# A change to a kernel

A Trainium2 kernel in raw Bass. Each change is traced through the code before it is run; then its result is given, and at the end why.

## The inputs

From the reference program:

~~~python
D_MODEL = 1024
BATCH = 1
SEQ = 512
DEPTH = 2
MEM_LEN = 256
Q_BLOCK = 128
NSA_Q_BLOCK = 32
N_BUCKETS = 32
MAX_DISTANCE = 128
RMS_EPS = 1e-6
ROPE_THETA = 10000.0
NEG_INF = -1e30
D_FF = 2816
A_HEADS = 8
A_KV = 2
A_GRP = A_HEADS // A_KV
A_DH = 64
CMP_LEN = 32
CMP_STRIDE = 16
SLC_LEN = 64
SLC_TOP = 16
WIN = 512
FORCE_BONUS = 1e3
B_HEADS = 8
B_DH = 64
IDX_HEADS = 8
IDX_DH = 32
IDX_TOPK_MAX = 256
C_HEADS = 8
C_Q_RANK = 256
C_KV_RANK = 128
C_DN = 64
C_DR = 32
C_DV = 64
D_HEADS = 4
D_DH = 64
D_DV = 128
X_HEADS = 4
X_DH = 128
N_BIAS_HEADS = A_HEADS + B_HEADS + D_HEADS
EV_SIZES = (A_HEADS * A_DH, 6 * A_KV * A_DH, 3 * A_HEADS,
            B_HEADS * B_DH, B_DH, B_DH, IDX_HEADS * IDX_DH, IDX_DH, IDX_HEADS)
EV_IN = sum(EV_SIZES)
EV_OUT = A_HEADS * A_DH + B_HEADS * B_DH
OD_SIZES = (C_Q_RANK, C_KV_RANK, C_DR, D_HEADS * 2 * D_DH, D_HEADS * 2 * D_DH, D_HEADS * D_DV)
OD_IN = sum(OD_SIZES)
OD_OUT = C_HEADS * C_DV + D_HEADS * D_DV
~~~

The reference program's inputs, by name, type and shape:

~~~text
x: float32 [1, 512, 1024]
mem: float32 [1, 256, 1024]
rel_bias_table: float32 [32, 20]
norm_pre: float32 [2, 4, 1024]
norm_post: float32 [2, 4, 1024]
mem_norm: float32 [2, 1024]
ffn_wg: float32 [2, 2, 1024, 2816]
ffn_wu: float32 [2, 2, 1024, 2816]
ffn_wd: float32 [2, 2, 2816, 1024]
ev_w_in: float32 [1, 1024, 2240]
ev_cmp_pe: float32 [1, 2, 32, 64]
ev_cmp_w: float32 [1, 2, 32, 64, 64]
ev_w_out: float32 [1, 1024, 1024]
od_w_in: float32 [1, 1024, 1952]
od_q_norm: float32 [1, 256]
od_kv_norm: float32 [1, 128]
od_w_uq: float32 [1, 256, 768]
od_w_ukv: float32 [1, 128, 1024]
od_lambda: float32 [1, 4, 64]
od_subln: float32 [1, 128]
od_w_out: float32 [1, 1024, 1024]
xa_wq: float32 [2, 1024, 512]
xa_wkv: float32 [2, 1024, 1024]
xa_wo: float32 [2, 512, 1024]
~~~

## The kernel

This version passes the check below. Parts that the changes do not touch are left out, as marked.

~~~python
import math
import numpy as np
import concourse.bass as bass
from concourse import mybir
F32, F32R, BF16, I32 = mybir.dt.float32, mybir.dt.float32r, mybir.dt.bfloat16, mybir.dt.int32
ACT, ALU, AXIS = mybir.ActivationFunctionType, mybir.AluOpType, mybir.AxisListType
P = 128
D, T, MEM, DFF, DEPTH = 1024, 512, 256, 2816, 2
KC = D // P
NT = T // P
MT = MEM // P
FC = DFF // P
BUCKETS, MAX_DIST = 32, 128
A_HEADS, B_HEADS, C_HEADS, D_HEADS, X_HEADS = 8, 8, 8, 4, 4
# ... lines 15 to 24 left out
LINE = T + P - 1
# ... lines 26 to 29 left out
HALF = (slice(0, T // 2), slice(T // 2, T))
# ... lines 31 to 33 left out
HALVED = {1: (7,), 3: (4, 5, 6, 7), 4: (7,), 5: (7,), 7: (4, 5, 6, 7), 8: (7,)}
# ... lines 35 to 94 left out
def build(nc, a):
    UNIT, CHUNK, N_UNITS = plan()
# ... lines 97 to 119 left out
    sq = [keep.put(f"sq{j}", [P, T], F32) for j in range(2)]
    sq_sum = keep.put("sq_sum", [P, T], F32)
# ... lines 122 to 173 left out
    score = [ev[:, VG, :], sq[0][:], sq_sum[:]]
# ... lines 175 to 207 left out
    mem_sq = [m.put(f"mem_sq{j}", [P, MEM], F32) for j in range(2)]
    mem_sum = m.put("mem_sum", [P, MEM], F32)
    xq = m.put("x_q", [P, X_HEADS, T], F32)
    xkv = m.put("x_kv", [P, 2 * X_HEADS, MEM], F32)
    xv = m.put("x_v", [P, X_HEADS, MT, P], F32)
    x_bufs = attention_buffers(m, "x")
    x_y = m.put("x_y", [P, KC, T], F32)
    m = Region(at_var)
    onehot = m.put("onehot", [BUCKETS + 1, LINE + 1], F32)
    table = m.put("table", [BUCKETS + 1, BIAS_HEADS], F32)
    lines = m.put("lines", [BIAS_HEADS, LINE + 1], F32)
    lam_in = m.put("lam_in", [P, 4, DH], F32)
    lam_pr = m.put("lam_pr", [P, 2, DH], F32)
    lines_dram = nc.dram_tensor("bias_lines", [BIAS_HEADS, LINE + 1], F32, kind="Internal").ap()
    line_rows = nc.dram_tensor("bias_line_rows", [BIAS_HEADS, P, LINE + 1], F32, kind="Internal").ap()
    bank = [nc.alloc_psum_tensor(f"bank{b}", [P, 512], F32) for b in range(8)]
    B_STAT, B_RT = 4, 5
    B_T, B_O = (6, 7), (3, 4)
    B_STEP = (6, 7)
    B_SPARE = 7
    scaled_y = [bank[6][:, h] for h in HALF]
    hi_copy = bank[7][:, HALF[0]].bitcast(F32R)
    hi_whole = bank[B_STAT][:].bitcast(F32R)
    r_half = (bank[B_RT][:, HALF[0]], bank[B_STAT][:, HALF[1]])
    def bank_of(name, c, half=0):
        kind = name.rstrip("0123")
        if kind in ("up", "ev_in", "od_in") and c == R:
            return B_SPARE
        if kind == "od_in" and c >= OD_FIRST:
            return (c + 1) % 2
        if kind == "down" and c == KC - 1 and half == 1:
            c -= 1
        return (CHUNK[name] + c) % R
    SQ_SLOTS = [t[:, h] for h in HALF for t in (step[0], step[1], sq[0], sq[1])]
    def sq_slot(i):
        half, c = divmod(i, KC)
        return sq_sum[:, HALF[half]] if c == 0 else SQ_SLOTS[(c - 1 + 7 * half) % 8]
    def pre_square(c):
# ... lines 246 to 251 stand in the diff
    sems = {}
    def sem(name):
        sems.setdefault(name, nc.alloc_semaphore(name))
        return sems[name]
    raw_loaded = [sem(f"raw_loaded{j}") for j in range(R)]
    slot_taken = sem("slot_taken")
    hi_split = sem("hi_split")
    split_done = sem("split_done")
    unit_done = sem("unit_done")
    chunk_out = sem("chunk_out")
    silu_done = sem("silu_done")
    prod_done = sem("prod_done")
    act_hi_done = sem("act_hi_done")
    act_done = sem("act_done")
    sq_done = sem("sq_done")
    sq_added = sem("sq_added")
    pre_added = sem("pre_added")
    stat_done = sem("stat_done")
    rsqrt_done = sem("rsqrt_done")
    r_turned = sem("r_turned")
    r_copied = sem("r_copied")
    x_done = sem("x_done")
    hi_copied = sem("hi_copied")
    half_done = sem("half_done")
    half_copied = sem("half_copied")
    last_sq = sem("last_sq")
    hi_done = sem("hi_done")
    lo_done = sem("lo_done")
    dve_done = sem("dve_done")
    turned = sem("turned")
    rows_done = sem("rows_done")
    mask_done = sem("mask_done")
    krope_done = sem("krope_done")
    krope_in = sem("krope_in")
    k_hi_done = sem("k_hi_done")
    k_lo_pool = sem("k_lo_pool")
    q_hi_done = sem("q_hi_done")
# ... lines 289 to 321 left out
    mla_ready = sem("mla_ready")
    diff_out = sem("diff_out")
    sub_sq = sem("sub_sq")
    sub_turned = sem("sub_turned")
    sub_normed = sem("sub_normed")
    sub_hi = sem("sub_hi")
    sub_lo = sem("sub_lo")
    const_in = sem("const_in")
    gains_in = sem("gains_in")
    first_hi = sem("first_hi")
    x_in = [sem(f"x_in{c}") for c in range(KC)]
    start_in = sem("start_in")
    lines_out = sem("lines_out")
    aux_in = sem("aux_in")
    out_done = sem("out_done")
    ones_set = sem("ones_set")
    tail_gained = sem("tail_gained")
    tail_turned = sem("tail_turned")
    tail_r = sem("tail_r")
    tail_mult = sem("tail_mult")
    tail_x = sem("tail_x")
    AUX = {"ev": 48, "mem0": 64, "od": 96, "mem1": 112}
    SQ = {}
    n_sq = n_stat = n_rs = n_rt = n_cp = 0
    for kind, k in [("pre", 0), ("post", 1), ("pre", 1), ("mem", 0), ("post", 2), ("pre", 2), ("post", 3), ("pre", 3),
                    ("post", 4), ("pre", 4), ("post", 5), ("pre", 5), ("cq", 0), ("ckv", 0), ("sub", 0), ("mem", 1),
                    ("post", 6), ("pre", 6), ("post", 7), ("pre", 7), ("post", 8)]:
        SQ[kind, k] = dict(sq=n_sq, stat=n_stat, rs=n_rs, rt=n_rt, cp=n_cp)
        halved = kind in ("pre", "post") and k in HALVED
        pieces = (1 + (kind == "post")) if halved else 1
        n_sq += {"cq": 2, "ckv": 1, "sub": 0}.get(kind, 8)
        n_sq += (KC if kind == "pre" else len(HALVED[k]) - 1) if halved else 0
        n_stat += pieces
        n_rs += pieces
        n_rt += pieces * (kind != "sub")
        n_cp += kind in ("pre", "mem")
    ADD, n_add = {}, 0
    for kind, k in [("post", 1), ("mem", 0), ("post", 2), ("post", 3), ("post", 4), ("post", 5), ("mem", 1), ("post", 6),
# ... lines 360 to 365 stand in the diff
    HALF0 = {s: sum((1 if len(HALVED[k]) == 1 else 6) for k in range(1, s) if k in HALVED) for s in range(9)}
    LAST0 = {s: sum(1 for k in range(1, s) if k in HALVED) for s in range(9)}
    COPIED0 = {s: sum(len(HALVED[k]) for k in range(1, s) if k in HALVED) for s in range(9)}
    SPLIT, n_split = {}, 0
    for name, k in [("pre0", 8), ("pre1", 16), ("ev_o", 8), ("mem0", 8), ("pre2", 8), ("xo0", 4), ("pre3", 16),
                    ("pre4", 16), ("pre5", 16), ("cq", 2), ("ckv", 1), ("od_o", C_HEADS // 2), ("mem1", 8), ("pre6", 8),
                    ("xo1", 4), ("pre7", 16)]:
        SPLIT[name] = n_split
        n_split += k
    TURN, n_turn = {}, 1
    for name, k in [("vg", 1), ("ev_v", 2), ("xv0", 4), ("dv", 4), ("xv1", 4)]:
        TURN[name] = n_turn
        n_turn += k
    V_ROWS = {"vg": 2, "ev_v": 3, "xv0": 12, "dv": 16, "xv1": 20}
    ev_heads = [h for f in range(A_HEADS // 2) for h in (f, f + 4)] + list(range(A_HEADS, A_HEADS + B_HEADS))
    STRIPS = {0: (ev_heads, ev_strip, [sem(f"ev_strip_in{j}") for j in range(4)], 2),
              2: (list(range(A_HEADS + B_HEADS, BIAS_HEADS)), od_strip, [sem(f"od_strip_in{j}") for j in range(3)], 1)}
    EV_POS = {h: k for k, h in enumerate(ev_heads)}
    def kind_of(job):
        phase, (kind, h, i) = job
        w = P * (i + 1)
        q = slice(P * i, P * i + P)
        off = T - P - P * i
        s = dict(blocks=i + 1, rows=P, w=w, mask=None, k_lo=None, scale=-DH ** -0.5)
        s.update(sums=None, opens=True, closes=True, turns=True)
        if kind.startswith("diff"):
            e = int(kind[-1])
            s.update(q=od[64 * e:64 * e + DH, DQ + h, q], k=od[64 * e:64 * e + DH, DK + h, 0:w], strip=h,
                     v=[dv[:, h, j, :] for j in range(i + 1)], parts=[(0, w, od_strip[h % 3][:, off:off + w], None)],
                     out=(h, slice(0, P), q), turns=e > 0, sums=diff_sum[:, 0, NT * h + i:NT * h + i + 1])
        else:
            s.update(q=xq[:, h, q], k=xkv[:, h, :], scale=-P ** -0.5, w=MEM, blocks=MT,
                     v=[xv[:, h, j, :] for j in range(MT)], parts=[(0, MEM, zero[:, 0:1].to_broadcast([P, MEM]), None)],
                     out=(h, slice(0, P), q), strip=None)
        return s
    MEM_SHARES = (range(0, 1), range(1, 3), range(3, 8))
    LAST_UNITS = {"down": 3 * KC, "ev_out": KC, "od_out": KC, "xo": KC // 2}
    OUT_KEY = ["ev_o", "xo0", None, "od_o", "xo1"]
# ... lines 404 to 416 left out
        if kind in ("slc", "win"):
# ... lines 418 to 438 left out
        for n, (kind, f, short) in enumerate(names):
# ... lines 440 to 504 left out
    with nc.Block() as block:
        @block.sync
        def _(sp):
            def load(j, src, cols):
                sp.dma_start(raw[j][:, 0:cols], src).then_inc(raw_loaded[j], 16)
            def load_x(c):
                sp.dma_start(x[:, c, :], a["x"][:, c, :]).then_inc(x_in[c], 16)
            def stream(u0, n, source, first=0, cols=KC * P):
                for k in range(first, n):
# ... lines 514 to 525 left out
            def ffn(f):
                first = 0
                if f == 0:
# ... lines 529 to 534 left out
                    first = R
                stream(UNIT[f"up{f}"], 2 * FC, lambda k: a["w_up"][f, k], first)
# ... lines 537 to 558 left out
            for half, t in enumerate(HALF):
# ... lines 560 to 566 left out
        def _(pool):
# ... lines 568 to 594 left out
            def units(u0, n, first=0):
                for k in range(first, n):
# ... lines 597 to 605 left out
            def pre_norm(s):
                for c in range(1, KC):
                    pool.wait_ge(sq_done, SQ["pre", s]["sq"] + c + 1)
                    if c > 1:
                        pool.wait_ge(pre_added, PRE_ADD[s] + c - 1)
                    pool.tensor_tensor(sq_sum[:], sq_sum[:], pre_square(c), ALU.add).then_inc(pre_added, 1)
            def pre_norm_halves(s):
                n = PRE_ADD[s]
                for half, last in enumerate((KC - 1, POOL_LAST)):
                    total = sq_sum[:, HALF[half]]
                    for c in range(1, last + 1):
                        pool.wait_ge(sq_done, SQ["pre", s]["sq"] + KC * half + c + 1)
# ... lines 618 to 621 left out
            def projection(name, n, s):
                for k in range(R):
                    straight(UNIT[name] + k)
                if s in HALVED:
# ... lines 626 to 636 left out
            def q_parts(k0, k1):
# ... lines 638 to 640 left out
                for k in range(k0, k1):
                    src, hi, lo = q_head(k)
# ... lines 643 to 651 left out
                    pool.tensor_scalar(hi, src, 1.0, 0.0, ALU.mult, ALU.add).then_inc(q_hi_done, 1)
                    pool.wait_ge(q_hi_done, k + 1)
                    pool.tensor_tensor(lo, src, hi.bitcast(F32), ALU.subtract).then_inc(q_lo_done, 1)
# ... lines 655 to 751 left out
            for half, t in enumerate(HALF):
# ... lines 753 to 755 left out
                    pool.wait_ge(tail_r, half + 1)
                    pool.tensor_tensor(y_ffn[:, c, t], y_ffn[:, c, t], r_sb[:, t], ALU.mult).then_inc(tail_mult, 1)
                    pool.wait_ge(tail_mult, k + 1)
                    pool.tensor_tensor(x[:, c, t], x[:, c, t], y_ffn[:, c, t], ALU.add).then_inc(tail_x, 1)
        @block.tensor
        def _(pe):
            def product(b, j, tile, hi, lo, first, last, n=T, at=0):
                w, out = slice(P * tile, P * tile + P), bank[b][:, at:at + n]
                pe.matmul(out, w_hi[j][:, w], hi, start=first, stop=False)
                pe.matmul(out, w_hi[j][:, w], lo, start=False, stop=False)
                return pe.matmul(out, w_lo[j][:, w], hi, start=False, stop=last)
            def chunk_of_unit(u, c, j, b, hi, lo, n=T):
                pe.wait_ge(split_done, u + 1)
                pe.wait_ge(chunk_out, c - R + 1)
                for k in range(KC):
                    mm = product(b, j, k, hi[:, k, 0:n], lo[:, k, 0:n], k == 0, k == KC - 1, n)
                mm.then_inc(unit_done, 1)
            def chunks(name, n, first, hi, lo, cols=T):
                u0, c0 = UNIT[name], CHUNK[name]
                for k in range(first, n):
                    if (n - k) % R == 0:
                        break
                    chunk_of_unit(u0 + k, c0 + k, (u0 + k) % R, (c0 + k) % R, hi, lo, cols)
                else:
                    return
                with pe.Fori(0, (n - k) // R) as i:
                    for b in range(R):
                        chunk_of_unit(R * i + u0 + k + b, R * i + c0 + k + b, (u0 + k + b) % R, (c0 + k + b) % R,
                                      hi, lo, cols)
            def sums(src, tiles, first, last):
                for i in range(tiles):
                    mm = pe.matmul(bank[B_STAT][:, i:i + 1], src[:, P * i:P * i + P], ones[:],
                                   start=first and i == 0, stop=last, skip_group_check=True)
                return mm
            def turn_r(key, tiles):
                pe.wait_ge(rsqrt_done, SQ[key]["rs"] + 1)
                for i in range(tiles):
                    mm = pe.transpose(bank[B_RT][:, P * i:P * i + P], rs[:, 3, i:i + 1].to_broadcast([P, P]), ident[:])
# ... lines 794 to 807 stand in the diff
                mm.then_inc(stat_done, 1)
            def turn_half(s, half):
                pe.wait_ge(rsqrt_done, SQ["post", s]["rs"] + half + 1)
                for i in (2 * half, 2 * half + 1):
                    mm = pe.transpose(r_half[half][:, P * (i % 2):P * (i % 2) + P], rs[:, 3, i:i + 1].to_broadcast([P, P]),
                                      ident[:])
                mm.then_inc(r_turned, 1)
                if s == 8:
                    for i in (2 * half, 2 * half + 1):
                        mm = pe.transpose(bank[B_SPARE][:, P * i:P * i + P], rs[:, 3, i:i + 1].to_broadcast([P, P]), ident[:])
                    mm.then_inc(tail_turned, 1)
            def post_norm(s, fill=None):
                key = ("post", s)
                if fill:
                    fill(0)
                pe.wait_ge(sq_added, ADD[key] + 6)
                sums(sq_sum, NT, True, False)
                pe.wait_ge(sq_done, SQ[key]["sq"] + KC)
                sums(sq[1], NT, False, True).then_inc(stat_done, 1)
                if fill:
                    fill(1)
                turn_r(key, NT)
            def spare_unit(name):
                u, c0 = UNIT[name] + R, CHUNK[name]
                pe.wait_ge(split_done, u + 1)
                pe.wait_ge(chunk_out, c0)
                for c in range(KC):
                    mm = product(bank_of(name, R), u % R, c, h_hi[:, c, :], h_lo[:, c, :], c == 0, c == KC - 1)
                mm.then_inc(unit_done, 1)
            def pre_norm(s, name):
                key, u0, c0 = ("pre", s), UNIT[name], CHUNK[name]
                for t in range(2 * KC + LAG[-1]):
                    for k in range(R):
                        i = t - LAG[k]
                        if not 0 <= i < 2 * KC:
                            continue
                        half, c = divmod(i, KC)
                        if k == 0:
                            pe.wait_ge(hi_done, SPLIT[f"pre{s}"] + i + 1)
                            pe.wait_ge(lo_done, SPLIT[f"pre{s}"] + i + 1)
                        if i == 0:
                            pe.wait_ge(split_done, u0 + k + 1)
                            pe.wait_ge(chunk_out, c0 if len(HALVED[s]) == 1 and k >= 2 else c0 - R + k + 1)
                        mm = product((c0 + k) % R, (u0 + k) % R, c, h_hi[:, c, HALF[half]], h_lo[:, c, HALF[half]],
# ... lines 852 to 858 left out
                    if t == 2 * KC:
                        pe.wait_ge(pre_added, PRE_ADD[s + 1])
                        sums(sq_sum, NT, True, False)
                        pe.wait_ge(sq_done, SQ[key]["sq"] + 2 * KC)
# ... lines 863 to 869 left out
            def pre_norm_by_halves(s, name):
                key, u0, c0 = ("pre", s), UNIT[name], CHUNK[name]
                for half in range(2):
                    for k in range(R):
# ... lines 874 to 880 left out
                        if half:
                            mm.then_inc(unit_done, 1)
                            if k == 1:
                                pe.wait_ge(pre_added, PRE_ADD[s + 1])
                                sums(sq_sum, NT, True, True).then_inc(stat_done, 1)
                            if k == 2:
                                turn_r(key, NT)
            def first_pre_norm():
                for t in range(KC + FIRST_LAG[-1]):
# ... lines 890 to 901 left out
                    if t == FIRST_SUMS:
                        pe.wait_ge(pre_added, 7)
                        sums(sq_sum, NT, True, True).then_inc(stat_done, 1)
# ... lines 905 to 909 left out
            def ffn(s, f):
# ... lines 911 to 929 left out
                for half, t in enumerate(HALF):
# ... lines 931 to 948 left out
            def turn_rows(key, k, src, tiles, to=None):
                n = TURN[key] + k
                to = B_T[n % 2] if to is None else to
                for i in range(tiles):
                    mm = pe.transpose(bank[to][:, P * i:P * i + P], src[:, P * i:P * i + P], ident[:])
# ... lines 954 to 1015 left out
            def quad_attention(phase, hooks={}):
# ... lines 1017 to 1064 left out
                def turn(s):
# ... lines 1066 to 1068 left out
                    for b, jobs in enumerate(g["banks"]):
# ... lines 1070 to 1077 left out
                        for job in jobs:
                            pe.wait_ge(job_scaled, g["scaled0"] + g["jobs"].index(job) + 1)
                            for k in range(job["i"] + 1):
                                to, frm = job["bank_cols"].start + P * k, job["cols"].start + P * k
                                mm = pe.transpose(out[:, to:to + P], g["set"][:, frm:frm + P], ident[:])
                        mm.then_inc(bank_turned, 1)
                def output(s):
                    g = groups[s]
                    to = bank[B_O[g["f"] % 2]]
# ... lines 1087 to 1090 left out
                    if g["kind"] == "cmp":
                        pe.wait_ge(bank_copied[0], g["copied0"][0] + 1)
                        for i in range(NT):
                            mm = pe.matmul(to[:, P * i:P * i + P], (vc, vc_odd)[i % 2][:],
# ... lines 1095 to 1098 left out
                    for at in (0, 2):
# ... lines 1100 to 1106 left out
                        for k in range(last + 1):
                            for job in pair:
                                frm = job["cols"].start + P * k
                                mm = pe.matmul(to[job["rows"], job["tok"]], job["v"][k], g["probT"][:, frm:frm + P],
# ... lines 1111 to 1124 left out
            def out_projection(name, s, mem, heads, order):
# ... lines 1126 to 1134 left out
                for k in range(1, KC):
                    if k == R + 1:
                        key = ("mem", mem)
                        pe.wait_ge(sq_added, ADD[key] + 7)
# ... lines 1139 to 1155 left out
            def even_mixer(s):
# ... lines 1157 to 1167 left out
                def index_logits(n):
                    i, first = 1 + n // 2, 4 * (n % 2)
                    if n:
                        pe.wait_ge(relu_done, 4 * n)
                    for j in range(4):
                        e = slice(IDX_DH * j, IDX_DH * j + IDX_DH)
                        pe.matmul(bank[4 + j][:, 0:P * (i + 1)], ev[e, IQ + first // 4, P * i:P * i + P],
# ... lines 1175 to 1186 left out
                for k, src in enumerate((VS, VW)):
                    pe.wait_ge(chunk_out, c0 + src + 1)
                    turn_rows("ev_v", k, ev[:, src, :], NT)
# ... lines 1190 to 1203 left out
            def cross(s, n):
# ... lines 1205 to 1222 left out
                for half, t in enumerate(HALF):
# ... lines 1224 to 1236 left out
            def odd_mixer(s):
                pre_norm(s, "od_in")
                c0 = CHUNK["od_in"]
                pe.wait_ge(sq_done, SQ["cq", 0]["sq"] + 2)
                sums(sq[0], NT, True, False)
                sums(sq[1], NT, False, True).then_inc(stat_done, 1)
# ... lines 1243 to 1245 left out
                pe.wait_ge(sq_done, SQ["ckv", 0]["sq"] + 1)
                sums(sq[0], NT, True, True).then_inc(stat_done, 1)
# ... lines 1248 to 1299 left out
                pe.wait_ge(rsqrt_done, SQ["sub", 0]["rs"] + 1)
# ... lines 1301 to 1332 left out
        def _(act):
            def pre_norm_parts(s):
                def square(c):
                    act.activation(pre_square(c), x[:, c, :], ACT.Square).then_inc(sq_done, 1)
# ... lines 1337 to 1341 left out
                    act.activation(hi_whole, x[:, c, :], ACT.Copy, scale=gains[:, g:g + 1]).then_inc(hi_copied, 1)
                    act.activation(h_hi[:, c, :], x[:, c, :], ACT.Copy, scale=gains[:, g:g + 1]).then_inc(hi_done, 1)
                    square(c)
            def first_norm_parts():
                for c in range(KC):
                    copy = bank[(B_STAT, B_RT)[c % 2]]
                    act.wait_ge(x_in[c], 16)
                    if c >= 2:
                        act.wait_ge(lo_done, c - 1)
                    g = G_PRE + c
                    act.activation(copy[:].bitcast(F32R), x[:, c, :], ACT.Copy, scale=gains[:, g:g + 1]).then_inc(first_hi, 1)
                    act.activation(h_hi[:, c, :], x[:, c, :], ACT.Copy, scale=gains[:, g:g + 1]).then_inc(hi_done, 1)
                for c in range(KC):
                    if c in (1, 2):
                        act.wait_ge(lo_done, KC if c == 1 else KC - 1)
                    if c >= 3:
                        act.wait_ge(pre_added, c - 2)
                    act.activation((bank[(B_STAT, B_RT)[c % 2]] if c else sq_sum)[:], x[:, c, :], ACT.Square).then_inc(sq_done, 1)
            def pre_norm_halves(s, name, y):
                def square(i):
                    half, c = divmod(i, KC)
                    if i == 5:
                        act.wait_ge(stat_done, SQ["post", s]["stat"] + 2)
                    if half and c >= 2:
                        act.wait_ge(pre_added, PRE_ADD[s] + c - 1)
                    act.activation(sq_slot(i), x[:, c, HALF[half]], ACT.Square).then_inc(sq_done, 1)
                for i in range(2 * KC):
                    half, c = divmod(i, KC)
                    t, g = HALF[half], G_PRE + KC * s + c
                    if i == (3 if len(HALVED[s]) == 1 else 1):
                        last_square(s, name, KC - 1)
                    if i == (4 if len(HALVED[s]) == 1 else 2):
                        last_copy(name, y, KC - 1)
                    act.wait_ge(x_done, X0[s] + i + 1)
                    act.activation(hi_copy, x[:, c, t], ACT.Copy, scale=gains[:, g:g + 1]).then_inc(hi_copied, 1)
                    act.activation(h_hi[:, c, t], x[:, c, t], ACT.Copy, scale=gains[:, g:g + 1]).then_inc(hi_done, 1)
                    square(i)
                pre_norm_r(s)
# ... lines 1380 to 1386 stand in the diff
                if c % 2:
# ... lines 1388 to 1394 stand in the diff
                last_square(s, name, c)
                last_copy(name, y, c)
            def pre_norm_r(s):
                act.wait_ge(r_turned, SQ["pre", s]["rt"] + 1)
                act.activation(r_sb[:], bank[B_RT][:], ACT.Copy).then_inc(r_copied, 1)
            def pre_norm(s):
                pre_norm_parts(s)
                pre_norm_r(s)
            def squares(s, name, y, n0=0, n1=KC):
                key = ("post", s)
                last_unit = UNIT[name] + LAST_UNITS[name.rstrip("0123")]
                for c in range(n0, n1):
                    src = y[:, c, :]
                    if c == KC - 1:
                        act.wait_ge(unit_done, last_unit)
                        src = bank[(CHUNK[name] + c) % R][:]
                    else:
                        act.wait_ge(chunk_out, CHUNK[name] + c + 1)
                    if c >= 3:
                        act.wait_ge(sq_added, ADD[key] + c - 2)
                    act.activation(post_square(c), src, ACT.Square).then_inc(sq_done, 1)
            def halved_squares(s, name, y):
                first = HALVED[s][0]
                squares(s, name, y, 0, first)
                for c in HALVED[s]:
                    if c in (6, 7):
                        act.wait_ge(sq_added, ADD["post", s] + (c - 4 if first == 4 else 5))
                    first_half(s, name, y, c)
                for c in HALVED[s][:-1]:
                    last_half(s, name, y, c)
                if s == 8:
                    for c in TAIL_POOL:
                        g = G_POST + KC * (s - 1) + c
                        act.activation(y[:, c, :], y[:, c, :], ACT.Copy, scale=gains[:, g:g + 1]).then_inc(tail_gained, 1)
                    act.wait_ge(tail_turned, 1)
                    act.activation(r_sb[:, HALF[0]], bank[B_SPARE][:, HALF[0]], ACT.Copy).then_inc(tail_r, 1)
                    last_half(s, name, y, KC - 1)
                    act.wait_ge(tail_turned, 2)
                    act.activation(r_sb[:, HALF[1]], bank[B_SPARE][:, HALF[1]], ACT.Copy).then_inc(tail_r, 1)
            def ffn(s, f, before=None):
                if s:
                    pre_norm_halves(s, *before)
                c0 = CHUNK[f"up{f}"]
                with act.Fori(0, FC // 2) as i:
                    for p in range(2):
                        act.wait_ge(chunk_out, 4 * i + c0 + 2 * p + 1)
                        act.activation(gate[p][:], gate[p][:], ACT.Silu).then_inc(silu_done, 1)
                halved_squares(s + 1, f"down{f}", y_ffn)
            def copy_rows(key, k, dst, tiles, frm=None):
                n = TURN[key] + k
                act.wait_ge(turned, n + 1)
                src = bank[B_T[n % 2] if frm is None else frm][:, 0:P * tiles].rearrange("p (i t) -> p i t", i=tiles)
                act.activation(dst, src, ACT.Copy).then_inc(rows_done, 1)
            def load_strip(phase, k):
                heads, bufs, strip_in, _ = STRIPS[phase]
                src = bass.AP(line_rows.tensor, P * (LINE + 1) * heads[k] + P - 1, [[LINE, P], [1, T]])
                act.dma_start(bufs[k % len(bufs)][:], src).then_inc(strip_in[k % len(bufs)], 16)
            def first_strips(phase):
                for k in range(len(STRIPS[phase][1])):
                    load_strip(phase, k)
            def attention(phase, hooks={}, early={}):
                infos, j0 = INFO[phase], JOB0[phase]
                logits, _, probTs = BUFS[phase]
                if phase in STRIPS:
                    heads, bufs, _, size = STRIPS[phase]
                def exp(s):
                    j, info = j0 + s, infos[s]
                    act.wait_ge(logit_done, j + 1)
# ... lines 1463 to 1486 left out
                def output_leaves(s):
                    f = infos[s]["out"][0]
                    act.wait_ge(pv_done, infos[s]["turn"] + 1)
                    src = bank[B_O[f % 2]]
                    if phase == 2:
                        act.activation(diff_o[:, f, :], src[:], ACT.Copy).then_inc(diff_out, 1)
                        act.activation(diff_sq[:, f, :], src[:], ACT.Square).then_inc(sub_sq, 1)
                    else:
                        act.activation(h_hi[:, f, :], src[:], ACT.Copy).then_inc(hi_done, 1)
# ... lines 1496 to 1506 left out
            def quad_attention(phase, hooks={}):
# ... lines 1508 to 1518 left out
                def copy(s, b):
# ... lines 1520 to 1523 left out
                    if g["kind"] == "cmp":
                        to, w = cmp_probT[:], NT * P // 2
                    else:
                        jobs = g["banks"][b]
                        to, w = g["probT"][:, jobs[0]["cols"].start:jobs[-1]["cols"].stop], jobs[-1]["bank_cols"].stop
                    act.activation(to, bank[QB_TURN[b]][:, 0:w], ACT.Copy).then_inc(bank_copied[b], 1)
                def strips(s):
                    first = groups[s]["strip"] - 1
                    for k in range(first + 2, first + 4):
# ... lines 1533 to 1562 left out
            def memory(n, split_key):
# ... lines 1564 to 1566 left out
                for c in range(KC):
                    g = G_MEM + KC * n + c
                    act.activation(mem_hi[:, c, :], mem_sb[:, c, :], ACT.Copy, scale=gains[:, g:g + 1]).then_inc(hi_done, 1)
                    if c >= 3:
                        act.wait_ge(sq_added, ADD["mem", n] + c - 2)
                    act.activation((mem_sum if c == 0 else mem_sq[c % 2])[:], mem_sb[:, c, :],
                                   ACT.Square).then_inc(sq_done, 1)
            def memory_r(n):
                act.wait_ge(r_turned, SQ["mem", n]["rt"] + 1)
                act.activation(r_mem[:], bank[B_RT][:, 0:MEM], ACT.Copy).then_inc(r_copied, 1)
            def even_mixer(s):
# ... lines 1578 to 1616 left out
                for g in range(2):
                    cols = slice(DH * g, DH * g + DH)
                    for at, to in ((GC * g, vc), (DH + GC * g, vc_odd)):
                        act.activation(to[at:at + N_CMP, cols], bank[4][0:N_CMP, P + DH * g:P + DH * g + DH],
# ... lines 1621 to 1631 left out
            def odd_mixer(s):
# ... lines 1633 to 1635 left out
                for k in range(2):
                    act.wait_ge(chunk_out, c0 + CQ + k + 1)
                    act.activation(sq[k][:], od[:, CQ + k, :], ACT.Square).then_inc(sq_done, 1)
                act.wait_ge(chunk_out, c0 + CKV + 1)
                act.wait_ge(stat_done, SQ["cq", 0]["stat"] + 1)
                act.activation(sq[0][:], od[:, CKV, :], ACT.Square).then_inc(sq_done, 1)
# ... lines 1642 to 1659 left out
                for k in range(4):
                    up_ready(act, 1, k)
                    src = bank[(b0 + k) % R]
                    act.activation(mla_q[0:DN, 2 * k + 1, :], src[DN:P, :], ACT.Copy).then_inc(chunk_out, 1)
                    act.activation(mla_q[0:DN, 2 * k, :], src[0:DN, :], ACT.Copy).then_inc(q_nope, 1)
# ... lines 1665 to 1708 left out
        def _(dve):
# ... lines 1710 to 1745 left out
                n_small[0] += 1
                rs_at[0] = n_small[0]
            def rsqrt(key, w, d, eps=None):
                dve.wait_ge(stat_done, SQ[key]["stat"] + 1)
                for k in range(10):
                    rsqrt_op(k, d, 0, w, eps)
            def pre_norm(s, c):
                g = G_PRE + KC * s + c
                dve.wait_ge(hi_copied, HI0[s] + c + 1)
                dve.scalar_tensor_tensor(h_lo[:, c, :], x[:, c, :], gains[:, g:g + 1], hi_whole.bitcast(F32),
                                         ALU.mult, ALU.subtract).then_inc(lo_done, 1)
            def pre_norm_r(s):
                rsqrt(("pre", s), NT, D)
                dve.wait_ge(r_copied, SQ["pre", s]["cp"] + 1)
            def seam(s, y, mem=None):
                rsqrt(("post", s), NT, D)
                dve.wait_ge(r_turned, SQ["post", s]["rt"] + 1)
                def scaled(c):
                    g = G_POST + KC * (s - 1) + c
                    if c >= 2:
                        dve.wait_ge(x_done, X0[s] + c - 1)
                    dve.scalar_tensor_tensor(bank[B_STEP[c % 2]][:], y[:, c, :], gains[:, g:g + 1], bank[B_RT][:],
                                             ALU.mult, ALU.mult).then_inc(dve_done, 1)
                    n_small[0] += 1
                scaled(0)
                for c in range(KC):
                    dve.wait_ge(dve_done, n_small[0])
                    dve.tensor_tensor(x[:, c, :], x[:, c, :], bank[B_STEP[c % 2]][:], ALU.add).then_inc(x_done, 1)
                    if c + 1 < KC:
                        scaled(c + 1)
                    if s < 8:
                        pre_norm(s, c)
                    if mem is not None and 3 <= c < 3 + X_HEADS:
                        leave_pair(f"xkv{mem}", c - 3)
                if s < 8:
                    pre_norm_r(s)
            def seam_halves(s, name, y):
                key, w = ("post", s), NT // 2
# ... lines 1784 to 1789 stand in the diff
                    for _ in range(steps_of.get((i, slot), 0)):
                        if steps[0] == 0:
                            dve.wait_ge(stat_done, SQ[key]["stat"] + 2)
                        rsqrt_op(steps[0], D, w, w)
                        steps[0] += 1
                own = [KC * half + c for half in range(2) for c in (range(KC) if s < 8 else TAIL_DVE)]
                def scaled(i):
                    half, c = divmod(i, KC)
                    t, g = HALF[half], G_POST + KC * (s - 1) + c
                    if i == KC:
                        dve.wait_ge(r_turned, SQ[key]["rt"] + 2)
                    if c in HALVED[s] and half == 0:
                        dve.wait_ge(half_copied, COPIED0[s] + c - HALVED[s][0] + 1)
                    if c in HALVED[s] and half == 1:
                        dve.wait_ge(chunk_out, CHUNK[name] + c + 1)
                    dve.scalar_tensor_tensor(scaled_y[own.index(i) % 2], y[:, c, t], gains[:, g:g + 1], r_half[half],
                                             ALU.mult, ALU.mult).then_inc(dve_done, 1)
                    n_small[0] += 1
                def add(i):
                    half, c = divmod(i, KC)
                    t = HALF[half]
                    dve.wait_ge(dve_done, n_small[0])
                    dve.tensor_tensor(x[:, c, t], x[:, c, t], scaled_y[own.index(i) % 2], ALU.add).then_inc(x_done, 1)
                def low(i):
                    half, c = divmod(i, KC)
                    t, g = HALF[half], G_PRE + KC * s + c
                    dve.wait_ge(hi_copied, HI0[s] + i + 1)
                    dve.scalar_tensor_tensor(h_lo[:, c, t], x[:, c, t], gains[:, g:g + 1], hi_copy.bitcast(F32),
                                             ALU.mult, ALU.subtract).then_inc(lo_done, 1)
                scaled(0)
                for n, i in enumerate(own):
                    add(i)
                    other_rsqrt(i, 0)
                    if n + 1 < len(own):
                        scaled(own[n + 1])
                    other_rsqrt(i, 1)
                    if s < 8:
                        low(i)
                    other_rsqrt(i, 2)
                if s < 8:
                    pre_norm_r(s)
            def leave(name, c, unit, dst, r):
                dve.wait_ge(unit_done, UNIT[name] + unit)
                b = bank_of(name, c)
                dve.tensor_tensor(dst, bank[b][:, 0:r.shape[-1]], r, ALU.mult).then_inc(chunk_out, 1)
            def leave_pair(name, p):
                dve.wait_ge(unit_done, UNIT[name] + 2 * p + 2)
                src = bank[(CHUNK[name] + p) % R][:].rearrange("p (k t) -> p k t", k=2)
                dve.tensor_tensor(xkv[:, 2 * p:2 * p + 2, :], src, r_mem[:].unsqueeze(1).to_broadcast([P, 2, MEM]),
                                  ALU.mult).then_inc(chunk_out, 2)
            def add_square(s, c):
                key = ("post", s)
                dve.wait_ge(sq_done, SQ[key]["sq"] + c + 1)
                if c > 1:
                    dve.wait_ge(sq_added, ADD[key] + c - 1)
                dve.tensor_tensor(sq_sum[:], sq_sum[:], post_square(c), ALU.add).then_inc(sq_added, 1)
            def halved_chunks(s, name, y, unit_of):
                first = HALVED[s][0]
                for c in range(first):
                    if c >= 2:
                        add_square(s, c - 1)
# ... lines 1851 to 1856 stand in the diff
                    if c >= 2:
                        add_square(s, c - 1)
                    dve.wait_ge(unit_done, UNIT[name] + unit_of(c))
                    if c == KC - 1:
                        dve.wait_ge(sq_done, SQ[key]["sq"] + KC)
                    dve.tensor_copy(y[:, c, :], bank[(CHUNK[name] + c) % R][:]).then_inc(chunk_out, 1)
            def ffn(s, f):
                u0, c0 = UNIT[f"up{f}"], CHUNK[f"up{f}"]
                def pair(i, first, p, gate_bank):
                    k, n = 4 * first + 2 * p, 2 * first + p
                    dve.wait_ge(unit_done, 4 * i + u0 + k + 1)
                    dve.tensor_tensor(gate[p][:], bank[gate_bank][:], r_sb[:], ALU.mult).then_inc(chunk_out, 1)
                    dve.wait_ge(unit_done, 4 * i + u0 + k + 2)
                    dve.tensor_tensor(up[p][:], bank[(c0 + k + 1) % R][:], r_sb[:], ALU.mult).then_inc(chunk_out, 1)
                    dve.wait_ge(silu_done, 2 * i + FC * f + n + 1)
                    dve.wait_ge(chunk_out, 4 * i + c0 + k + 2)
                    dve.tensor_tensor(up[p][:], gate[p][:], up[p][:], ALU.mult).then_inc(prod_done, 1)
                    dve.wait_ge(prod_done, 2 * i + FC * f + n + 1)
                    dve.tensor_scalar(act_hi[:, 2 * i + n, :], up[p][:], 1.0, None, ALU.mult).then_inc(act_hi_done, 1)
                    dve.wait_ge(act_hi_done, 2 * i + FC * f + n + 1)
                    dve.tensor_tensor(act_lo[:, 2 * i + n, :], up[p][:], act_hi[:, 2 * i + n, :].bitcast(F32),
                                      ALU.subtract).then_inc(act_done, 1)
                for first in range(2):
                    for p in range(2):
                        pair(0, first, p, bank_of(f"up{f}", 4 * first + 2 * p))
                with dve.Fori(0, FC // 2 - 2) as i:
                    for p in range(2):
                        pair(i, 2, p, (c0 + 2 * p) % R)
                halved_chunks(s + 1, f"down{f}", y_ffn, lambda c: 3 * (c + 1))
                seam_halves(s + 1, f"down{f}", y_ffn)
            def memory(n):
                key = ("mem", n)
                for c in range(KC):
                    g = G_MEM + KC * n + c
                    dve.wait_ge(hi_done, SPLIT[f"mem{n}"] + c + 1)
                    dve.scalar_tensor_tensor(mem_lo[:, c, :], mem_sb[:, c, :], gains[:, g:g + 1],
                                             mem_hi[:, c, :].bitcast(F32), ALU.mult, ALU.subtract).then_inc(lo_done, 1)
                    if c:
                        dve.wait_ge(sq_done, SQ[key]["sq"] + c + 1)
                        if c > 1:
                            dve.wait_ge(sq_added, ADD[key] + c - 1)
                        dve.tensor_tensor(mem_sum[:], mem_sum[:], mem_sq[c % 2][:], ALU.add).then_inc(sq_added, 1)
# ... lines 1899 to 2032 left out
            def even_mixer(s):
# ... lines 2034 to 2047 left out
                first = gates[:, 0, 0:3 * A_HEADS:3]
                small(dve.tensor_scalar(first, first, row_ok[:], None, ALU.mult))
# ... lines 2050 to 2090 left out
                dve.wait_ge(r_copied, SQ["mem", 0]["cp"] + 1)
# ... lines 2092 to 2098 left out
            def odd_mixer(s):
# ... lines 2100 to 2104 left out
                for key, d, cs, g0, lo in ((("cq", 0), 2 * P, (CQ, CQ + 1), G_Q, (cq_lo[:, 0, :], cq_lo[:, 1, :])),
# ... lines 2106 to 2108 left out
                    dve.wait_ge(r_turned, SQ[key]["rt"] + 1)
# ... lines 2110 to 2127 left out
                first, eps = diff_sum[:, 0, :], diff_sum[:, 1, :]
                small(dve.scalar_tensor_tensor(eps, first, EPS, first, ALU.mult, ALU.mult))
# ... lines 2130 to 2156 left out
                dve.wait_ge(r_copied, SQ["mem", 1]["cp"] + 1)
# ... lines 2158 to 2170 left out
            for c in range(1, KC):
                dve.wait_ge(sq_done, c + 1)
                if c > 1:
                    dve.wait_ge(pre_added, c - 1)
                dve.tensor_tensor(sq_sum[:], sq_sum[:], bank[(B_STAT, B_RT)[c % 2]][:], ALU.add).then_inc(pre_added, 1)
# ... lines 2176 to 2180 left out
            for at_, to in ((0, 1), (3, 5), (7, 8)):
                half = gains[:, G_POST + KC * at_:G_POST + KC * to]
# ... lines 2183 to 2197 left out
    half = DR // 2
# ... lines 2199 to 2271 left out
~~~

## The check

Each version is built for the chip and then run in the instruction-level simulator with its race detector on. The run must end, and the outputs must be finite and agree with the reference within bounds. A version can fail by a data race, a semaphore race, a deadlock, NaN or inf, wrong values, a read of memory that it has not written, or a refusal by the build. The simulator fills memory that was never written with NaN and refuses most reads of bytes that still belong to an earlier tile.

## Change 1, to the kernel above

~~~diff
--- before.py
+++ after.py
@@ -246,6 +246,10 @@
         return (sq_sum, *x_bufs[1], *x_bufs[2])[c][:]
     def post_square(c):
         return sq_sum[:] if c == 0 else sq[1][:] if c == KC - 1 else bank[B_STEP[c % 2]][:]
+    def added(s):
+        return (4, 5, 6) if len(HALVED[s]) > 1 else ()
+    def added_late(s):
+        return (4, 5) if len(HALVED[s]) > 1 else ()
     def post_buf(s, c):
         return (step[0], step[1], sq[0], sq[1])[c - 4] if len(HALVED[s]) > 1 else sq[1]
     B_S = [(0, 1, 2, 5), (0, 1, 2, 5), (2, 5), (0, 1, 2), (0, 1, 2, 5)]
@@ -360,6 +364,7 @@
                     ("post", 7), ("post", 8)]:
         ADD[kind, k] = n_add
         n_add += 7 if kind == "mem" else HALVED.get(k, (7,))[0] - 1
+        n_add += len(added(k)) + len(added_late(k)) if k in HALVED and kind == "post" else 0
     PRE_ADD = {s: sum((KC + POOL_LAST - 1 if k in HALVED else KC - 1) for k in range(s)) for s in range(9)}
     X0 = {s: sum((2 * KC if k in HALVED else KC) for k in range(1, s)) for s in range(9)}
     HI0 = {s: sum((2 * KC if k in HALVED else KC) for k in range(1, s)) for s in range(9)}
@@ -794,14 +799,15 @@
                 mm.then_inc(r_turned, 1)
             def half_sums(s, half):
                 key, first = ("post", s), HALVED[s][0]
-                pe.wait_ge(sq_added, ADD[key] + first - 1)
+                alone = [c for c in HALVED[s] if c not in (added_late(s) if half else added(s))]
+                pe.wait_ge(sq_added, ADD[key] + first - 1 + len(added(s)) + half * len(added_late(s)))
                 pe.wait_ge(sq_done, SQ[key]["sq"] + first + (half + 1) * len(HALVED[s]) - half)
                 if half:
                     pe.wait_ge(last_sq, LAST0[s] + 1)
                 for i in (2 * half, 2 * half + 1):
                     pe.matmul(bank[B_STAT][:, i:i + 1], sq_sum[:, P * i:P * i + P], ones[:],
                               start=i == 2 * half, stop=False, skip_group_check=True)
-                for c in HALVED[s]:
+                for c in alone:
                     for i in (2 * half, 2 * half + 1):
                         mm = pe.matmul(bank[B_STAT][:, i:i + 1], post_buf(s, c)[:, P * i:P * i + P], ones[:],
                                        start=False, stop=c == KC - 1, skip_group_check=True)
@@ -1380,7 +1386,11 @@
             def first_half(s, name, y, c):
                 src = bank[bank_of(name, c)][:, HALF[0]]
                 act.wait_ge(half_done, HALF0[s] + c - HALVED[s][0] + 1)
-                act.activation(post_buf(s, c)[:, HALF[0]], src, ACT.Square).then_inc(sq_done, 1)
+                to = post_buf(s, c)[:, HALF[0]]
+                if c in added(s):
+                    act.wait_ge(sq_added, ADD["post", s] + c - 2)
+                    to = post_square(c)[:, HALF[0]]
+                act.activation(to, src, ACT.Square).then_inc(sq_done, 1)
                 act.activation(y[:, c, HALF[0]], src, ACT.Copy).then_inc(half_copied, 1)
             def last_square(s, name, c):
                 src = bank[bank_of(name, c, 1)][:, HALF[1]]
@@ -1388,7 +1398,11 @@
                     act.wait_ge(unit_done, UNIT[name] + (3 * KC if len(HALVED[s]) == 1 else c // 2 + 1))
                 else:
                     act.wait_ge(half_done, HALF0[s] + 4 + (c - 4) // 2 + 1)
-                act.activation(post_buf(s, c)[:, HALF[1]], src, ACT.Square).then_inc(last_sq if c == KC - 1 else sq_done, 1)
+                to = post_buf(s, c)[:, HALF[1]]
+                if c in added_late(s):
+                    act.wait_ge(sq_added, ADD["post", s] + 6)
+                    to = post_square(c)[:, HALF[1]]
+                act.activation(to, src, ACT.Square).then_inc(last_sq if c == KC - 1 else sq_done, 1)
             def last_copy(name, y, c):
                 act.activation(y[:, c, HALF[1]], bank[bank_of(name, c, 1)][:, HALF[1]], ACT.Copy).then_inc(chunk_out, 1)
             def last_half(s, name, y, c):
@@ -1784,6 +1798,8 @@
                 dve.wait_ge(stat_done, SQ[key]["stat"] + 1)
                 for k in range(10):
                     rsqrt_op(k, D, 0, w)
+                for c in added_late(s):
+                    add_half(s, c, 1)
                 dve.wait_ge(r_turned, SQ[key]["rt"] + 1)
                 steps_of, steps = SECOND_RSQRT if s < 8 else LAST_RSQRT, [0]
                 def other_rsqrt(i, slot):
@@ -1851,6 +1867,13 @@
                     dve.wait_ge(unit_done, UNIT[name] + unit_of(c))
                     dve.tensor_copy(y[:, c, :], bank[bank_of(name, c)][:]).then_inc(chunk_out, 1)
                 add_square(s, first - 1)
+                for c in added(s):
+                    add_half(s, c, 0)
+            def add_half(s, c, half):
+                key, t = ("post", s), HALF[half]
+                dve.wait_ge(sq_done, SQ[key]["sq"] + c + 1 + half * len(HALVED[s]))
+                dve.wait_ge(sq_added, ADD[key] + (c + 2 if half else c - 1))
+                dve.tensor_tensor(sq_sum[:, t], sq_sum[:, t], post_square(c)[:, t], ALU.add).then_inc(sq_added, 1)
             def output_chunks(s, name, y, unit_of, c0=0, c1=KC):
                 key = ("post", s)
                 for c in range(c0, c1):
~~~

### Trace

1. Hunks in the diff's order.
   - `added(s)` and `added_late(s)`: (4, 5, 6) and (4, 5) where `HALVED[s]` has four entries (s = 3 and 7), else empty.
   - `ADD` loop: five more counts of `sq_added` for post 3 and post 7.
   - `half_sums` (PE): fewer matmuls over `post_buf`, larger `sq_added` waits; bank 4, `sq_sum`, `sq`.
   - `first_half` (ACT): squares of chunks 4, 5, 6 go to `post_square(c)`, so banks 6, 7, 6, columns 0 to 255, after a `sq_added` wait.
   - `last_square` (ACT): chunks 4, 5 go to banks 6, 7, columns 256 to 511, after `ADD + 6`.
   - `seam_halves` (DVE): `add_half(s, c, 1)` for 4, 5 between the first rsqrt and the `r_turned` wait.
   - `halved_chunks` (DVE): `add_half(s, c, 0)` for 4, 5, 6 at the end; `add_half` is defined.

2. Do the names exist where used? `added` stands in `build` ahead of the `ADD` loop and reads the module's `HALVED`. The new `ADD` line is guarded by `k in HALVED and kind == "post"`, so `HALVED[2]` is never looked up and mem entries gain nothing. `half_sums`, `first_half` and the DVE helpers get s from `HALVED`. `add_half` is a sibling of `halved_chunks`, bound before either caller runs.

3. Does the count match? For s = 3, first = 4. The base is `HALVED.get(k)[0] - 1` = 3, from `add_square` of 1, 2, 3. `add_half` adds three then two, reaching ADD+8. The formula gives 3 + 3 + 2 = 8. For lists of one the total stays 6. All visible later waits go through `ADD`, so the shift carries to post 4, mem 1 and after.

4. DVE first halves. `add_half(4, 0)` waits `sq_done` at SQ+5 and `sq_added` at ADD+3. ACT's `sq_done` counts are four from `squares` (c 0 to 3), then 5, 6, 7, 8 from `first_half` of 4, 5, 6, 7. So 5 means chunk 4's square has landed. For c = 5 the waits are 6 and ADD+4, for c = 6 they are 7 and ADD+5. Each read of `sq_sum` waits for the preceding add, so the same-engine read after write has its semaphore.

5. Can ACT overwrite a bank before DVE has added it? Earlier tenants: c = 1 in bank 7, c = 2 in bank 6, c = 3 in bank 7. `first_half(4)` waits ADD + 4 - 2 = ADD+2, so chunk 2's add is over and bank 6 is free; DVE may be reading bank 7 for chunk 3, a different bank. `first_half(5)` waits ADD+3, so bank 7 is free. `first_half(6)` waits ADD+4, so `add_half(4, 0)` has finished with bank 6, while `add_half(5, 0)` may read bank 7. `first_half(7)` writes `sq[1]`, in SBUF. The Trainium skill states that ScalarE and VectorE on one bank and quadrant collide even at disjoint columns; no pair here shares a bank in time.

6. Second halves on ACT. `last_square(4)` waits ADD+6, meaning all three first-half adds are done, then writes bank 6 columns 256 to 511. `last_square(5)` does the same in bank 7. `last_square(6)` still goes to `post_buf` = `sq[0]`. Their `sq_done` counts are 9, 10, 11. `add_half(4, 1)` waits SQ + 4 + 1 + 4 = 9 and ADD+6; `add_half(5, 1)` waits SQ+10 and ADD+7. When DVE reads bank 6, ACT can be in bank 7 or in SBUF; when it reads bank 7, ACT has moved on to `sq[0]`. No collision.

7. Do the sums hold every chunk once? Half 0: `sq_sum` has 0 to 6, `alone` = [7], so all eight. Half 1: `sq_sum` has 0 to 5, `alone` = [6, 7], eight again. The stop flag falls on c = 7, which is in both lists. The waits are ADD+6 with SQ+8 for half 0, and ADD+8 with SQ + 4 + 8 - 1 = SQ+11 plus `last_sq` for half 1. `add_half(.., 1)` touches only `sq_sum[:, HALF[1]]`, and half 0's matmuls read columns 0 to 255, so those bytes are disjoint.

8. Is there a cycle? DVE now stops in `seam_halves` for PE's second-half chunks 4 and 5, by way of ACT. Before stopping it has waited `stat_done + 1` and issued the ten rsqrt ops, so `turn_half(3, 0)`, which needs `rsqrt_done`, is satisfied even if PE issues it ahead of the second-half products. PE's `half_sums(3, 1)` needs `last_sq`, which ACT issues in `pre_norm_halves` at i == 1, after `x_done` of i = 0, and that needs `r_turned` from half 0; so PE has to turn half 0 before the second sums. The late adds depend only on half-1 products and ACT's `last_half` loop over 4, 5, 6, which precedes `pre_norm_halves`. The half-1 products were not shown waiting on DVE work after `halved_chunks`; PE's lines 1224 to 1236 are left out, so their precise order is not visible. Chunks 0 to 3 leave their banks inside the `range(first)` loop, before the first `add_half`, so chunks 4 to 7 can start.

9. And early in that chain: DVE waits for `sq_done` 7, ACT's `first_half(6)` waits ADD+4, supplied by `add_half(4, 0)`, which needs only `sq_done` 5. ACT's older waits ADD+2 and ADD+3 for c = 6, 7 are weaker. It drains.

10. What takes banks 6 and 7 next? `scaled_y` is bank 6, both halves, written by DVE after both late adds, whose waits for ADD+6 and ADD+7 cover DVE's earlier reads of bank 6, and ACT's last bank 6 write is covered by `sq_done` 9. `hi_copy` is bank 7, columns 0 to 255, written by ACT after `x_done`, which DVE raises after `add_half(5, 1)`. `spare_unit` on bank 7 waits `chunk_out` at `c0`, hence all of xo's chunks including `last_copy(7)`, and its products read `h_hi`. PE's transposes into bank 7 in `turn_half` apply to s == 8 only.

11. Does the next norm overwrite `sq_sum` too early? `square(0)` writes half 0 after `x_done`, itself behind half 0's `stat_done`. `square(8)` writes half 1 after the i == 5 wait for `stat_done + 2`, which follows the second sums and so the late adds. Pool's adds wait `sq_done` counts of the pre norm, whose totals (8 + 3) are unchanged.

12. Operand legality: `add_half` has one PSUM input, one SBUF input and an SBUF output on DVE; ACT writes F32 to PSUM. Both are allowed. Every half bank read was written in that half by the matching chunk.

13. Weighing. No fault was found. The riskiest new access is ACT's write of chunk 4's second half into bank 6 while DVE may still be adding chunk 6 from it; `act.wait_ge(sq_added, ADD["post", s] + 6)` closes it. The remaining doubt is PE's hidden order in the cross block and any literal `sq_added` count there. The forecast is that the version will pass.

Verdict before the run: it passes the check (chance of passing: 87 in 100).

### Result

The version passed the check. It also gave the right result on a Trainium2 chip.

## Why change 1 passed

A near version failed with a data race:

~~~text
PsumBankConflict: PSUM bank conflict (core 0): Activation WRITE(bank6) and the earlier DVE READ(bank6) both use PSUM bank 6, partitions 0-31, and nothing orders them: the earlier instruction is DVE instruction #945 and engine Activation is only synchronized with DVE instructions through #944.
Prior Instruction I-15720 : DVE TensorTensor wait:S[sq_added]>=24 out=[dt.float32@sq_sum_68_set:[[512, 128], [1, 256]]] in=[dt.float32@sq_sum_68_set:[[512, 128], [1, 256]], dt.float32@bank6_set:[[512, 128], [1, 256]]] op=AluOpType.add  update:S[sq_added]++1
[cut]
~~~

From that version to this one:

~~~diff
--- before.py
+++ after.py
@@ -1401,5 +1401,5 @@
                 to = post_buf(s, c)[:, HALF[1]]
                 if c in added_late(s):
-                    act.wait_ge(sq_added, ADD["post", s] + c + 1)
+                    act.wait_ge(sq_added, ADD["post", s] + 6)
                     to = post_square(c)[:, HALF[1]]
                 act.activation(to, src, ACT.Square).then_inc(last_sq if c == KC - 1 else sq_done, 1)
@@ -1433,5 +1433,5 @@
                 for c in HALVED[s]:
                     if c in (6, 7):
-                        act.wait_ge(sq_added, ADD["post", s] + (c - 2 if first == 4 else 5))
+                        act.wait_ge(sq_added, ADD["post", s] + (c - 4 if first == 4 else 5))
                     first_half(s, name, y, c)
                 for c in HALVED[s][:-1]:
~~~

The easiest break is PSUM bank 6 at the turn from first halves to second halves. `add_half(6, 0)` on DVE reads bank 6, and ACT's next write there is `last_square(4)`, which puts columns 256 to 511 in the same bank. Different columns do not help: the Trainium skill's PSUM page counts collisions by bank and 32-partition quadrant, and the message names bank 6, partitions 0-31.

The line that orders the pair is `act.wait_ge(sq_added, ADD["post", s] + 6)`. Three plain adds and three `add_half(.., 0)` make six increments, so all first-half adds have ended.

The near version waited `ADD["post", s] + c + 1`, which is ADD+5 for chunk 4. For post 3, ADD is 6 + 7 + 6 = 19. The named DVE instruction waits for `sq_added` >= 24, so it is the add of chunk 6. ADD+5 proves only the add before it, as the message says: "only synchronized with DVE instructions through #944". Chunk 5 already waited for ADD+6 there.

The other differing wait, for c of 6 and 7, reached ADD+5 at most in the near version, so it did not cover the pair either.

The trace in hindsight. Step 13 decided it, with step 6: it names ACT's bank 6 write against the add of chunk 6 and the line that closes it, the very pair the near version reports. Step 11 has one false aside: "sq_done counts of the pre norm, whose totals (8 + 3)". The pre norm adds 8 + 8 = 16; 8 + 3 = 11 is the post norm's total. Both are unchanged, so the conclusion stands. Step 8 left the products' order open because PE's lines in the cross block are left out; the passing run settles that doubt, and step 13's about literal `sq_added` counts.

To carry over. When two halves of a square go through one PSUM bank in turn, count the semaphore up to the last reader of that bank, including a later chunk that shares it by parity. Disjoint columns do not separate engines in a bank.
